# A change to a kernel

A Trainium2 kernel in Tile. Each change is traced through the code before it is run; then its result is given, and at the end why.

## The inputs

From the reference program:

~~~python
D_MODEL = 1024
BATCH = 1
SEQ = 512
DEPTH = 1
DEC_BATCH = 1
DEC_SEQ = 256
PAST_LEN = 128
D_FF = 2816
D_SSM = D_MODEL // 2
SSM_GROUP = 16
N_SSM_GROUPS = D_SSM // SSM_GROUP
SSM_STATE = 64
N_HEADS = 8
QK_NOPE = 64
QK_ROPE = 32
V_HEAD = 64
D_ATTN = N_HEADS * V_HEAD
Q_RANK = (3 * D_MODEL) // 8
KV_RANK = D_MODEL // 4
D_IN = D_SSM + Q_RANK + KV_RANK + QK_ROPE
D_MIX = D_SSM + D_ATTN
Q_BLOCK = 128
ROPE_THETA = 10000.0
EPS = 1e-6
DT_MIN = 1e-3
DT_MAX = 1e-1
kernel_name = 'hybrid_s5_mla_macaron_encoder'
F32 = jnp.float32
_first_inputs = setup_inputs
_narrow_inputs = setup_inputs
~~~

The reference program's inputs, by name, type and shape:

~~~text
x_prompt: float32 [1, 512, 1024]
x_sample: float32 [1, 256, 1024]
g_ffn1_pre: float32 [1, 1024]
w_ffn1_gate: float32 [1, 1024, 2816]
w_ffn1_up: float32 [1, 1024, 2816]
w_ffn1_down: float32 [1, 2816, 1024]
g_ffn1_post: float32 [1, 1024]
g_mix_pre: float32 [1, 1024]
w_in: float32 [1, 1024, 1184]
lam_re_fwd: float32 [1, 32, 64]
lam_im_fwd: float32 [1, 32, 64]
log_dt_fwd: float32 [1, 32]
b_re_fwd: float32 [1, 32, 64, 16]
b_im_fwd: float32 [1, 32, 64, 16]
c_re_fwd: float32 [1, 32, 16, 64]
c_im_fwd: float32 [1, 32, 16, 64]
lam_re_bwd: float32 [1, 32, 64]
lam_im_bwd: float32 [1, 32, 64]
log_dt_bwd: float32 [1, 32]
b_re_bwd: float32 [1, 32, 64, 16]
b_im_bwd: float32 [1, 32, 64, 16]
c_re_bwd: float32 [1, 32, 16, 64]
c_im_bwd: float32 [1, 32, 16, 64]
d_skip: float32 [1, 512]
w_glu: float32 [1, 512, 512]
b_glu: float32 [1, 512]
g_ssm_out: float32 [1, 512]
g_q: float32 [1, 384]
w_uq: float32 [1, 384, 768]
g_kv: float32 [1, 256]
w_ukv: float32 [1, 256, 1024]
g_att_out: float32 [1, 512]
w_out: float32 [1, 1024, 1024]
g_mix_post: float32 [1, 1024]
g_ffn2_pre: float32 [1, 1024]
w_ffn2_gate: float32 [1, 1024, 2816]
w_ffn2_up: float32 [1, 1024, 2816]
w_ffn2_down: float32 [1, 2816, 1024]
g_ffn2_post: float32 [1, 1024]
~~~

## The kernel

This version passes the check below. Parts that the changes do not touch are left out, as marked.

~~~python
from itertools import chain
from contextlib import ExitStack, contextmanager, nullcontext
import numpy as np
import concourse.bass as bass
import concourse.tile as tile
from concourse import mybir
F32 = mybir.dt.float32
F32R = mybir.dt.float32r
AF = mybir.ActivationFunctionType
ALU = mybir.AluOpType
AX = mybir.AxisListType
PSUM = bass.MemoryType.PSUM
D = 1024
DFF = 2816
NT = 768
NJ = 8
EPS = 1e-6
NTILE = NT // 128
NPAIR = DFF // 256
HALF = NT // 2
RUNS = [(64 * j, 64 * j + 64, 0, j) for j in range(NJ)] + [(512 + 32 * j, 544 + 32 * j, 1, j) for j in range(NJ)]
SEQ = (slice(0, 512), slice(512, 768))
def half(i):
    return slice(HALF * i, HALF * i + HALF)
PACE = (2.0, 0.3)
KPACE = 1.1
BACK = 27
WOUT = (35, 36, 37, 38)
AHEAD = 3
ENGINES = {str(getattr(mybir.EngineType, n)) for n in ("PE", "DVE", "Activation", "Pool")}
class Kernel:
    N6, N4, N2 = 20, 15, 6
    def __init__(self, tc, A, outs):
        self.tc, self.nc, self.A, self.outs = tc, tc.nc, A, outs
        self.credit, self.latest = 0, {}
        self.turns, self.free = [0, 0], False
    def s6(self, name, shape, dtype=F32):
        return self.pool.tile([128, *shape], dtype, tag="s6", name=name, bufs=self.N6)
    def w4(self, name, shape, dtype=F32R):
        return self.pool.tile([128, *shape], dtype, tag="w4", name=name, bufs=self.N4)
    def t2(self, name, shape, dtype=F32):
        return self.pool.tile([128, *shape], dtype, tag="t2", name=name, bufs=self.N2)
    def load(self, src, shape, name="raw", tile=None):
        t = (tile or self.w4)(name, shape, F32)
        self.loaded = self.nc.sync.dma_start(t, src)
        return t
    def late(self, dst, src):
        order = mybir.DependencyInfo(mybir.DependencyClass.NoSync, mybir.DependencyReason.DATA)
        i = self.nc.sync.dma_start(dst, src)
        self.tc.add_manual_dep(i.ins, self.loaded.ins.name, order, reason="late")
    def big(self, name, shape):
        return self.pool.tile([128, *shape], F32, tag="a24", name=name, bufs=1)
    def bank(self, tag, shape, name):
        return self.ps.tile(shape, F32, tag=tag, name=name, bufs={"gu": 4, "dn": 2, "bg": 2}[tag])
    def gu(self, shape, name="ps"):
        self.turns[0] += 1
        return self.bank("bg" if self.free and self.turns[0] % 5 == 0 else "gu", shape, name)
    def dn(self, shape, name="ps"):
        self.turns[1] += 1
        return self.bank("bg" if self.free and self.turns[1] % 3 == 0 else "dn", shape, name)
    def bg(self, shape, name="ps"):
        return self.bank("bg", shape, name)
    def split(self, hi, lo, src, eng=None):
        self.nc.scalar.copy(hi, src)
        (eng or self.nc.vector).tensor_tensor(lo, src, hi.bitcast(F32), op=ALU.subtract)
    def opnd(self, src, eng=None):
        t = self.w4("w", [2, 4, 128])
        self.split(t[:, 0], t[:, 1], src, eng)
        return t[:, 0], t[:, 1]
    def wrow(self, src):
        h, l = (self.w4("w", [1024]) for _ in range(2))
        self.split(h, l, src)
        return h, l
    def prod(self, ps, A, B, start, stop):
        for k in range(4):
            first = start and k == 0
            self.nc.tensor.matmul(ps, A[0][:, k, :], B[0][:, k, :], start=first, stop=False, skip_group_check=True)
            self.nc.tensor.matmul(ps, A[0][:, k, :], B[1][:, k, :], start=False, stop=False, skip_group_check=True)
            self.nc.tensor.matmul(ps, A[1][:, k, :], B[0][:, k, :], start=False, stop=stop and k == 3, skip_group_check=True)
    def chain(self, ps, pairs):
        for i, (lh, ll, rh, rl) in enumerate(pairs):
            last = i == len(pairs) - 1
            self.nc.tensor.matmul(ps, lh, rh, start=i == 0, stop=False)
            self.nc.tensor.matmul(ps, lh, rl, start=False, stop=False)
            self.nc.tensor.matmul(ps, ll, rh, start=False, stop=last)
    def runs(self, x, t, drams):
        which, n, j0 = (0, 2, 2 * t) if t < 4 else (1, 4, 4 * t - 16)
        rows, k = drams[which][0].rearrange("(k j) d -> j k d", j=NJ), 128 // n
        return [(rows[j0 + i], x[k * i : k * i + k]) for i in range(n)]
    def load_x(self, x, t, drams):
        for src, dst in self.runs(x, t, drams):
            self.nc.sync.dma_start(dst, src)
    def store_x(self, drams, x, t, ch):
        for dst, src in self.runs(x, t, drams):
            self.nc.sync.dma_start(dst[:, ch], src)
    def bcast(self, t, name):
        self.nc.sync.dma_start(t, self.A[name][0, :].partition_broadcast(128))
        return t
    def rms_factor(self, ss, n):
        nc = self.nc
        r = self.small.tile([128, 1], F32, tag="r", name="r", bufs=4)
        if len(ss) > 1:
            nc.gpsimd.tensor_tensor(ss[0], ss[0], ss[1], op=ALU.add)
        nc.gpsimd.tensor_scalar(r, ss[0], 1.0 / n, EPS, op0=ALU.mult, op1=ALU.add)
        nc.gpsimd.tensor_tensor(r, r, self.mhalf, op=ALU.pow)
        return r
    def sumsq(self, src, junk):
        ss = self.small.tile([128, 1], F32, tag="ss", name="ss", bufs=4)
        self.nc.scalar.activation(junk, src, AF.Square, accum_out=ss)
        return ss
    def rms_cols(self, S, n, name):
        nc = self.nc
        ps = self.dn([128, 8], "ps_r")
        for t in range(NTILE):
            nc.tensor.matmul(ps[:, t : t + 1], S[:, 128 * t : 128 * t + 128], self.ones, start=True, stop=True)
        r = self.small.tile([128, NTILE], F32, name=name)
        nc.vector.tensor_scalar(r, ps[:, :NTILE], 1.0 / n, EPS, op0=ALU.mult, op1=ALU.add)
        nc.gpsimd.tensor_tensor(r, r, self.mhalf.broadcast_to([128, NTILE]), op=ALU.pow)
        return r
    def normed(self, xn, x, g, spare):
        r = self.rms_factor([self.sumsq(x, spare)], D)
        self.nc.vector.scalar_tensor_tensor(xn, x, r, g, op0=ALU.mult, op1=ALU.mult)
    def turn(self, xn, t, bl, bank=None):
        nh, c = t // 3, slice(128 * (t % 3), 128 * (t % 3) + 128)
        banks = []
        for kh in range(2):
            if (kh, nh) not in bl["B"]:
                bl["B"][kh, nh] = tuple(self.s6(f"B{kh}{nh}{z}", [4, HALF], F32R) for z in "hl")
            banks.append((bank or self.dn)([128, 4, 128], "ps_t"))
            for k in range(4):
                self.nc.tensor.transpose(banks[kh][:, k, :], xn[:, (4 * kh + k) * 128 : (4 * kh + k + 1) * 128], self.ident)
        def done():
            for kh, ps in enumerate(banks):
                hi, lo = bl["B"][kh, nh]
                self.split(hi[:, :, c], lo[:, :, c], ps)
        return done
    def rows(self, acc, produce, g_post, residual, store, g_pre=None, bl=None):
        X, Y, last = {}, {}, NTILE - 1
        stt, pool = self.nc.vector.scalar_tensor_tensor, self.nc.gpsimd
        for s in range(NTILE + (0 if bl is None else 4)):
            t, u = s - 1, s - 2 if bl is not None else -1
            turning = -1 if bl is None else s - 3 if s <= NTILE else s - 4 if s > NTILE + 1 else -1
            with self.in_order():
                if s < NTILE:
# ... lines 145 to 153 left out
                if turning >= 0:
                    turned = self.turn(Y.pop(turning), turning, bl)
                if 0 <= t < NTILE:
                    stt(Y[t], acc[:, t, :], r_t, g_post, op0=ALU.mult, op1=ALU.mult)
                    pool.tensor_tensor(X[t], X[t], Y[t], op=ALU.add)
                    store(X[t], t, slice(0, D))
                if 0 <= u < NTILE:
                    stt(Y[u], X[u], r_u, g_pre, op0=ALU.mult, op1=ALU.mult)
                if turning >= 0:
                    turned()
                if s < NTILE:
                    done()
                    done = produce(s, 1)
                    if bl is None and s == last:
                        ss = []
                        for h in range(2):
                            ch = slice(512 * h, 512 * h + 512)
                            if h:
                                done()
                            Y[h] = self.s6("y", [512])
                            ss.append(self.sumsq(acc[:, s, ch], Y[h]))
                        r = self.rms_factor(ss, D)
                        for h, eng in enumerate((pool, self.nc.vector)):
                            ch = slice(512 * h, 512 * h + 512)
                            stt(Y[h], acc[:, s, ch], r, g_post[:, ch], op0=ALU.mult, op1=ALU.mult)
                            eng.tensor_tensor(X[s][:, ch], X[s][:, ch], Y[h], op=ALU.add)
# ... lines 180 to 184 left out
    def in_order(self):
        traced = self.nc.cur_bb.bb.instructions
        n = len(traced)
        yield
        order = mybir.DependencyInfo(mybir.DependencyClass.NoSync, mybir.DependencyReason.DATA)
        for i in traced[n:]:
            e = str(i.engine)
            if e in ENGINES:
                if self.latest.get(e):
                    self.tc.add_manual_dep(i, self.latest[e], order, reason="in order")
                self.latest[e] = i.name
    def combos(self, bl, out):
        def whole(kh, nh, eng):
            f = self.s6(f"F{kh}{nh}", [4, HALF])
            hi, lo = bl["B"][kh, nh]
            eng.tensor_tensor(f, hi.bitcast(F32), lo.bitcast(F32), op=ALU.add)
            return f
        def parts(name, src, eng):
            out[name] = h, l = tuple(self.s6(name + z, [4, HALF], F32R) for z in "hl")
            self.nc.scalar.copy(h, src)
            eng.tensor_tensor(l, src, h.bitcast(F32), op=ALU.subtract)
# ... lines 206 to 226 left out
    def group(self, last, calls):
        for n, call in enumerate(calls):
            i = call()
            if n == 0 and last is not None:
                order = mybir.DependencyInfo(mybir.DependencyClass.NoSync, mybir.DependencyReason.DATA)
                self.tc.add_manual_dep(i.ins, last.ins.name, order, reason="one group at a time in a bank")
        return i
    def behind(self, steps, count=1):
        traced = self.nc.cur_bb.bb.instructions
        n = len(traced)
        last = {}
        for i in traced[max(0, n - 400) :]:
            last[str(i.engine)] = i.name
        self.credit += count
        while self.credit >= 1:
            self.credit -= 1
            next(steps, None)
        order = mybir.DependencyInfo(mybir.DependencyClass.NoSync, mybir.DependencyReason.DATA)
        for i in traced[n:]:
            if str(i.engine) in last:
                self.tc.add_manual_dep(i, last[str(i.engine)], order, reason="background")
    def ffn(self, bl, wnames, way_out, n_plain, feed, lead, background=iter(()), read=lambda nh: None):
        nc, A = self.nc, self.A
        tt, stt = nc.vector.tensor_tensor, nc.vector.scalar_tensor_tensor
        wv = {m: A[n][0].rearrange("(h k p) f -> h p k f", h=2, p=128) for m, n in zip("gu", wnames)}
        wd = A[wnames[2]][0]
        B = bl["B"]
# ... lines 254 to 256 left out
        def load_m(m, q, tile=None):
            raws[m, q] = [self.load(wv[m][kh][:, :, 256 * q : 256 * q + 256], [4, 256], tile=tile) for kh in range(2)]
        def load_d(q):
            for f in (2 * q, 2 * q + 1):
                raws["d", f] = self.load(wd[128 * f : 128 * f + 128, :], [D])
        def cut(raw, i):
            return raw[:, :, 128 * i : 128 * i + 128]
        def gate_done(hs, i, nh, ps):
            nc.scalar.activation(hs[:, i, half(nh)], ps, AF.Silu)
        def up_done(hs, q, i, nh, ps):
            s = hs[:, i, half(nh)]
            tt(s, s, ps, op=ALU.mult)
            if (2 * q + i) not in hid:
                hid[2 * q + i] = self.s6("hid", [2, NT], F32R)
            h = hid[2 * q + i]
            self.split(h[:, 0, half(nh)], h[:, 1, half(nh)], s)
        def plain(q):
            ops = {}
            def get(m, i):
                ops[m, i] = [self.opnd(cut(raws[m, q][kh], i), start if m == "g" and q == 0 else None) for kh in range(2)]
# ... lines 277 to 350 left out
        def row_of(qs):
# ... lines 352 to 356 left out
            acc = state["acc"]
            def product(t, dh, bank):
                c, sl = slice(128 * t, 128 * t + 128), slice(512 * dh, 512 * dh + 512)
                ps = bank([128, 512], "ps_d")
                self.chain(ps, [(hid[f][:, 0, c], hid[f][:, 1, c], w[0][:, sl], w[1][:, sl]) for f, w in zip(fs, ws)])
                def done():
                    if first:
                        nc.scalar.copy(acc[:, t, sl], ps)
                    else:
                        tt(acc[:, t, sl], acc[:, t, sl], ps, op=ALU.add)
                return done
            return acc, product
        def down(q, side=background):
            product = row_of([q])[1]
            for t in range(NTILE):
                for dh in range(2):
                    product(t, dh, self.dn)()
                    if side is background:
                        self.behind(side, PACE[1])
                if side is not background:
                    next(side, None)
        read(0)
        load_m("g", 0)
        T, Q = {}, NPAIR - 1
        for q in range(NPAIR):
# ... lines 382 to 398 left out
            U = self.s6("U", [2, 2, HALF])
# ... lines 400 to 409 left out
        for _ in background:
            pass
        acc, product = row_of([Q - 1, Q])
        return way_out(acc, lambda t, dh: product(t, dh, lambda *a: self.bank("gu", *a)))
    def exp(self, new, x):
        nc = self.nc
        y, c = new("e_y"), new("e_c")
        nc.gpsimd.tensor_tensor(y, self.euler.broadcast_to([128, 32]), x, op=ALU.pow)
        e32 = float(np.float32(np.e))
        nc.vector.tensor_scalar(c, x, -(float(np.log(np.float64(e32))) - 1.0), 1.0, op0=ALU.mult, op1=ALU.add)
        nc.vector.tensor_tensor(y, y, c, op=ALU.mult)
        return y
    def cmul(self, t, o, a, b, eng):
        eng.tensor_tensor(t, a[1], b[1], op=ALU.mult)
        eng.tensor_tensor(o[0], a[0], b[0], op=ALU.mult)
        eng.tensor_tensor(o[0], o[0], t, op=ALU.subtract)
        eng.tensor_tensor(t, a[0], b[1], op=ALU.mult)
        eng.tensor_tensor(o[1], a[1], b[0], op=ALU.mult)
        eng.tensor_tensor(o[1], o[1], t, op=ALU.add)
    def ssm_setup(self):
        nc, A = self.nc, self.A
        dirs = (("fwd", slice(0, 64)), ("bwd", slice(64, 128)))
        dma = nc.sync.dma_start
        tt, ts, stt = nc.vector.tensor_tensor, nc.vector.tensor_scalar, nc.vector.scalar_tensor_tensor
        sm = self.s6("ssm_s", [48, 32])
        used = [0]
        def new(_, k=1):
            used[0] += k
            v = sm[:, used[0] - k : used[0], :]
            return v[:, 0, :] if k == 1 else v
        tA, tC = self.s6("ssm_a", [1536]), self.s6("ssm_c", [1088])
        Bm = tA[:, :1024].rearrange("p (g r c) -> p g r c", r=2, g=32)
        QW = [z.rearrange("p (g r i) -> p g r i", g=32, r=2) for z in (tA[:, 1024:], self.t2("ssm_q", [512]))]
        PW = tC[:, :576].rearrange("p (r m g) -> p r m g", r=2, g=32)
        q = [tC[:, 576 + 256 * x : 832 + 256 * x].rearrange("p (i g) -> p i g", i=8) for x in range(2)]
        nat = self.t2("lam_nat", [2, 128])
        ldt = new("ldt")
        for d, s in dirs:
            for ri, p in enumerate(("re", "im")):
                dma(nat[:32, ri, s], A[f"lam_{p}_{d}"][0])
                dma(Bm[s, :, ri, :], A[f"b_{p}_{d}"][0].rearrange("g p c -> p g c"))
            dma(ldt[s, :], A[f"log_dt_{d}"][0, :].partition_broadcast(64))
        for _ in range(4):
            yield
        ps = self.bg([128, 2, 32], "ps_lam")
        for ri in range(2):
            nc.tensor.transpose(ps[:, ri, :], nat[:32, ri, :], self.ident[:32, :32])
        lre, lim = new("lre"), new("lim")
        nc.vector.tensor_copy(lre, ps[:, 0, :])
# ... lines 459 to 463 left out
        tt(ar, lre, dt, op=ALU.mult)
        tt(ai, lim, dt, op=ALU.mult)
        E = self.exp(new, ar)
# ... lines 467 to 471 left out
        ts(n, n, -magic, None, op0=ALU.add)
        left, first = 2 * np.pi, True
        for bits in (8, 8, 8, 24):
            e = 2.0 ** (bits - 1 - np.floor(np.log2(left)))
            c = np.floor(left * e) / e
            stt(r, n, -float(c), ai if first else r, op0=ALU.mult, op1=ALU.add)
            left, first = left - c, False
        lim_pi = float(np.nextafter(np.float32(np.pi), np.float32(0)))
        ts(r, r, lim_pi, -lim_pi, op0=ALU.min, op1=ALU.max)
# ... lines 481 to 484 left out
        tt(cs, cs, cs, op=ALU.mult)
# ... lines 486 to 493 left out
        tt(den, lre, lre, op=ALU.mult)
        tt(t0, lim, lim, op=ALU.mult)
        tt(den, den, t0, op=ALU.add)
        nc.vector.reciprocal(den, den)
        tt(fr, nr, lre, op=ALU.mult)
        tt(t0, ni, lim, op=ALU.mult)
        tt(fr, fr, t0, op=ALU.add)
        tt(fr, fr, den, op=ALU.mult)
        tt(fi, ni, lre, op=ALU.mult)
        tt(t0, nr, lim, op=ALU.mult)
        tt(fi, fi, t0, op=ALU.subtract)
        tt(fi, fi, den, op=ALU.mult)
# ... lines 506 to 516 left out
        yield
        for h, order in ((slice(0, 64), slice(None, None, -1)), (slice(64, 128), slice(None))):
            for r in range(2):
                for x, sign in ((0, 1.0), (1, 2.0 * r - 1)):
                    ts(QW[x][h, :, r, :].rearrange("p g i -> p i g"), q[x][h, order, :], sign, None, op0=ALU.mult)
        yield
        tB, tD = self.s6("ssm_b", [2, 528]), self.s6("ssm_d", [1152])
        fx = new("fx", 4).rearrange("p (x r) g -> p x g r", x=2)
        for r in range(2):
            ts(fx[:, 0, :, r], fr, 1.0, None, op0=ALU.mult)
            ts(fx[:, 1, :, r], fi, 2.0 * r - 1, None, op0=ALU.mult)
        fB, fT = (z.rearrange("p r (g c) -> p g r c", c=16) for z in (tB[:, :, :512], tD[:, :1024].rearrange("p (r x) -> p r x", r=2)))
        spread = [fx[:, x, :, :, None].broadcast_to([128, 32, 2, 16]) for x in range(2)]
        nc.vector.memset(tB[:, :, 512:], 0.0)
        tt(fB, Bm, spread[0], op=ALU.mult)
        tt(fT[:, :, ::-1, :], Bm, spread[1], op=ALU.mult)
        tt(fB, fB, fT, op=ALU.add)
        dma(self.dB, tB)
        yield
        tD = self.s6("ssm_d", [1152])
        PX = [tD[:, 576 * x : 576 * x + 576].rearrange("p (g r i) -> p g r i", g=32, r=2) for x in range(2)]
        for x in range(2):
            for r in range(2):
                sign = -1.0 if x and r else 1.0
                ts(PX[x][0:64, :, r, :].rearrange("p g i -> p i g"), PW[0:64, x], sign, None, op0=ALU.mult)
                ts(PX[x][64:128, :, r, :].rearrange("p g i -> p i g"), PW[64:128, x, ::-1, :], sign, None, op0=ALU.mult)
            yield
        dma(self.dP, tD)
        W = {}
        for b in range(17):
            if b < 16:
                W[b] = self.t2("ssm_w", [512])
                self.product(W[b], self.t2("ssm_t", [512]), Bm, QW, 2 * b, 8)
                yield
            if b:
                ps, w = self.bg([128, 4, 128], "ps_m"), W.pop(b - 1)
                for x in range(4):
                    nc.tensor.transpose(ps[:, x, :], w[:, 128 * x : 128 * x + 128], self.ident)
                stg = self.t2("ssm_stg", [4, 128])
                nc.scalar.copy(stg, ps)
                dma(self.dM[:, 2 * b - 2 : 2 * b].rearrange("p g r n -> p (g r) n"), stg)
                yield
    def product(self, out, tmp, a, b, g0, n):
        tt = self.nc.vector.tensor_tensor
        wide = [128, 4, n, 16]
        a = a[:, g0 : g0 + 2].rearrange("p g r c -> p (g r) c")[:, :, None, :].broadcast_to(wide)
        b0, b1 = (z[:, g0 : g0 + 2].rearrange("p g r i -> p (g r) i")[:, :, :, None].broadcast_to(wide) for z in b)
        to = lambda z: z.rearrange("p (x i c) -> p x i c", x=4, c=16)
        tt(to(out), a, b0, op=ALU.mult)
        tt(tmp.rearrange("p (g r n) -> p g r n", g=2, r=2)[:, :, ::-1, :], a, b1, op=ALU.mult)
        tt(out, out, tmp, op=ALU.add)
    def ssm_back(self):
        nc, A = self.nc, self.A
        dma = nc.sync.dma_start
        tt, stt = nc.vector.tensor_tensor, nc.vector.scalar_tensor_tensor
        tB, tD = self.s6("ssm_b", [1024]), self.s6("ssm_d", [1152])
        CT = tB.rearrange("p (g r c) -> p g r c", r=2, g=32)
        PX = [tD[:, 576 * x : 576 * x + 576].rearrange("p (g r i) -> p g r i", g=32, r=2) for x in range(2)]
        dma(tD, self.dP)
        craw = self.s6("craw", [2, 4, 128])
        for ri, p in enumerate(("re", "im")):
            for d, s in (("fwd", slice(0, 64)), ("bwd", slice(64, 128))):
                dma(craw[:, ri, :, s], A[f"c_{p}_{d}"][0].rearrange("(b g) c p -> (g c) b p", b=4))
        dsk = self.small.tile([64, 16], F32, name="dsk")
        nc.gpsimd.memset(dsk, 0.0)
        for q_ in range(2):
            dma(dsk[32 * q_ : 32 * q_ + 16, :], A["d_skip"][0].rearrange("(b q c) -> q c b", q=2, c=16)[q_])
        mask = self.small.tile([64, 16], F32, name="mask")
        dma(mask, A["c_mask"])
        yield
        for ri in range(2):
            ps = self.bg([128, 4, 128], "ps_c")
            for b in range(4):
                nc.tensor.transpose(ps[:, b, :], craw[:, ri, b, :], self.ident)
            nc.scalar.copy(CT[:, :, ri, :], ps.rearrange("p b (g c) -> p (b g) c", c=16))
        yield
        def matrices(b):
            t = self.s6("ssm_w", [1488])
            v = {"b": b, "CL": t[:, :576].rearrange("p (g r i c) -> p g r i c", g=2, r=2, c=16),
                 "fB": t[:, 1152:1248].rearrange("p (r x) -> p r x", r=2), "KF": t[:64, 1248:1488]}
            dma(v["fB"], self.dB[:, :, 32 * b : 32 * b + 48])
            self.product(t[:, :576], t[:, 576:1152], CT, PX, 2 * b, 9)
            return v
        def outputs(v):
            for s, i0 in ((slice(0, 64), 1), (slice(64, 128), 0)):
                dma(self.dO[s, 2 * v["b"] : 2 * v["b"] + 2].rearrange("p g r n -> p (g r) n"),
                    v["CL"][s, :, :, i0 : i0 + 8, :].rearrange("p g r i c -> p (g r) (i c)"))
        def kernels(v, d):
            s, i0 = ((slice(0, 64), 0), (slice(64, 128), 1))[d]
            b, fB, CL, KF = (v[z] for z in ("b", "fB", "CL", "KF"))
            ps = self.bg([64, 128], "ps_k")
            for g in range(2):
                for x in range(2):
                    nc.tensor.matmul(ps[32 * g : 32 * g + 32, :], fB[s, x, 16 * g : 16 * g + 32],
                                     CL[s, g, x, i0 : i0 + 8, :].rearrange("p i c -> p (i c)"), start=x == 0, stop=x == 1)
            if d == 0:
                nc.scalar.copy(KF[:, 112:240], ps)
                stt(KF[:, 112:128], mask, dsk[:, b : b + 1], KF[:, 112:128], op0=ALU.mult, op1=ALU.add)
            else:
                nc.scalar.copy(KF[:, 0:112], ps[:, 0:112])
                tt(KF[:, 112:128], KF[:, 112:128], ps[:, 112:128], op=ALU.add)
                dma(self.dK[64 * b : 64 * b + 64, :], KF)
        ready = []
        for b in range(17):
            if b < 16:
                ready.append(matrices(b))
            if b:
                v = ready.pop(0)
                outputs(v)
                kernels(v, 0)
                kernels(v, 1)
            yield
    def chunks(self, dram):
        return [(k0, dram[:, a:b].rearrange("(g c) (j k) -> j c g k", c=16, j=NJ)) for k0, a, b in ((0, 0, 512), (64, 512, 768))]
    def mix(self, bl, before):
        nc, A = self.nc, self.A
        tt, ts, stt = nc.vector.tensor_tensor, nc.vector.tensor_scalar, nc.vector.scalar_tensor_tensor
        B = bl["B"]
        w_in = A["w_in"][0].rearrange("(h k p) f -> h p k f", h=2, p=128)
        tok = lambda t: slice(128 * t, 128 * t + 128)
        def columns(c0, n, tile=self.w4):
            raw = [self.load(w_in[kh][:, :, c0 : c0 + 128 * n], [4, 128 * n], tile=tile) for kh in range(2)]
            return ([self.opnd(raw[kh][:, :, 128 * i : 128 * i + 128]) for kh in range(2)] for i in range(n))
        def from_h(op, i, nh, done):
            ps = self.gu([128, HALF])
            for kh in range(2):
                self.prod(ps, op[kh], B[kh, nh], kh == 0, kh == 1)
            done(i, nh, ps)
        uT = [self.s6("uT", [2, NT]) for _ in range(2)]
        U = [self.s6("U", [16, 96]) for _ in range(2)]
        def u_done(i, nh, ps):
            u = uT[i // 2][:, i % 2, half(nh)]
            nc.scalar.copy(u, ps)
            nc.sync.dma_start(self.dU[128 * i : 128 * i + 128, half(nh)], u)
            if i % 2:
                gb = i // 2
                for k0, src in self.chunks(self.dU[256 * gb : 256 * gb + 256, :]):
                    for j in (range(6) if nh == 0 else range(6, 8)) if k0 == 0 else range(8 * nh):
                        q = nc.sync
                        q.dma_start(U[gb][16 * j : 16 * j + 16, :, k0 : k0 + src.shape[3]], src[j])
        cols = columns(0, 2)
        w_u = [next(cols)]
        next(before)
        w_u += [next(cols)]
        more = columns(256, 2, self.s6)
        for i in range(4):
            next(before, None)
            with self.in_order():
                from_h(w_u[i], i, 0, u_done)
                if i < 2:
                    w_u += [next(more)]
        for i in range(4):
            from_h(w_u[i], i, 1, u_done)
        back = self.ssm_back()
        w_q = [*columns(512, 2), *columns(768, 1)]
        XS = self.big("XS", [2, 32, 96])
        for b in range(8):
            raw = self.load(self.dM[:, 4 * b : 4 * b + 4], [4, 2, 128])
            for h in range(2):
                g0 = 4 * b + 2 * h
                ps = self.dn([128, 2, 2, 96], "ps_x")
                for g in range(2):
                    for x in range(2):
                        nc.tensor.matmul(ps[:, g, x, :], raw[:, 2 * h + g, x, :], U[(g0 + g) // 16][:, (g0 + g) % 16, :], start=True, stop=True)
                o = XS[:, :, g0 : g0 + 2, :].rearrange("p r g s -> p g r s")
                nc.scalar.copy(o[0:64, :, :, 1:96], ps[0:64, :, :, 0:95])
                nc.vector.tensor_copy(o[64:128, :, :, 1:64], ps[64:128, :, :, 63:0:-1])
                nc.scalar.copy(o[64:128, :, :, 65:96], ps[64:128, :, :, 95:64:-1])
        nc.gpsimd.memset(XS[:, :, :, 0:65:64], 0.0)
        def recurrence():
            L, step = self.lam8, nc.gpsimd.tensor_tensor
            for s in range(2, 64):
                n = 2 if s < 32 else 1
                cut = lambda v: XS[:, :, :, v : v + 65 : 64] if n == 2 else XS[:, :, :, v : v + 1]
                prev, cur = cut(s - 1), cut(s)
                a, b = (self.small.tile([128, 2, 32, n], F32, tag=z, name=z, bufs=2) for z in ("rec_a", "rec_b"))
                step(a, prev, L[:, 0:1, :, None].broadcast_to([128, 2, 32, n]), op=ALU.mult)
                step(b, prev[:, ::-1], L[:, 1:3, :, None].broadcast_to([128, 2, 32, n]), op=ALU.mult)
                step(a, a, cur, op=ALU.add)
                step(cur, a, b, op=ALU.add)
                yield
        rec = recurrence()
        def steps(n):
            for _ in range(n):
                next(rec, None)
        gq = self.small.tile([128, 3], F32, name="gq")
        self.late(gq, A["g_q"][0].rearrange("(t p) -> p t", p=128))
        qcT = [self.s6("qcT", [2, NT], F32R) for _ in range(3)]
        Sq = self.s6("Sq", [2, NT])
        def q_done(i, nh, ps):
            g, h = gq[:, i : i + 1], half(nh)
            nc.scalar.activation(qcT[i][:, 0, h], ps, AF.Copy, scale=g)
            stt(qcT[i][:, 1, h], ps, g, qcT[i][:, 0, h].bitcast(F32), op0=ALU.mult, op1=ALU.subtract)
            s = 1 if i else 0
            nc.scalar.activation(Sq[:, s, h], ps, AF.Square)
            if s:
                nc.gpsimd.tensor_tensor(Sq[:, 0, h], Sq[:, 0, h], Sq[:, 1, h], op=ALU.add)
            steps(2)
        for nh in range(2):
            for i in range(3):
                from_h(w_q[i], i, nh, q_done)
                self.behind(back, KPACE)
        wk = []
        for k0, n in ((0, 3), (3, 3), (6, 2)):
            raw = self.load(A["w_in"][0].rearrange("(k p) f -> p k f", p=128)[:, k0 : k0 + n, 896:1184], [n, 288])
            h, l = (self.w4("w", [n, 288]) for _ in range(2))
            self.split(h, l, raw)
            wk += [(h[:, i, :], l[:, i, :]) for i in range(n)]
        kvT = [self.s6("kvT", [2, NT], F32R) for _ in range(2)]
        g_kv = self.w4("g_kv", [256], F32)
        self.bcast(g_kv, "g_kv")
        rk = self.w4("ropek", [6, 64], F32)
        nc.sync.dma_start(rk, A["c_ropek"])
        kpe = self.small.tile([128, 6, 32], F32, name="kpe")
        two = lambda z: z.rearrange("p (s x) -> p s x", s=2)
        for t in range(NTILE):
            c = tok(t % 3)
            ps = self.gu([128, 288], "ps_kv")
            self.chain(ps, [(*(z[:, k % 4, c] for z in B[k // 4, t // 3]), *wk[k]) for k in range(8)])
            kv = self.t2("kv", [288])
            r = self.rms_factor([self.sumsq(ps[:, :256], kv[:, :256])], 256)
            stt(kv[:, :256], ps[:, :256], r, g_kv, op0=ALU.mult, op1=ALU.mult)
            tt(kpe[:, t, :], ps[:, 256:], rk[:, t, :32], op=ALU.mult)
            tt(two(kv[:, 256:]), two(ps[:, 256:])[:, ::-1, :], two(rk[:, t, 32:]), op=ALU.mult)
            tt(kpe[:, t, :], kpe[:, t, :], kv[:, 256:], op=ALU.add)
            pt = self.dn([128, 2, 128], "ps_t")
            for x in range(2):
                nc.tensor.transpose(pt[:, x, :], kv[:, 128 * x : 128 * x + 128], self.ident)
                nc.scalar.copy(kvT[x][:, 0, tok(t)], pt[:, x, :])
                tt(kvT[x][:, 1, tok(t)], pt[:, x, :], kvT[x][:, 0, tok(t)].bitcast(F32), op=ALU.subtract)
            self.behind(back, KPACE)
            steps(1)
        rq = self.rms_cols(Sq[:, 0, :], 384, "rq")
        nrq = self.small.tile([128, 6], F32, name="nrq")
# ... lines 751 to 753 left out
        for k in range(3):
            raw = self.load(A["w_uq"][0, 128 * k : 128 * k + 128, :].rearrange("p (h d) -> p h d", h=8), [8, 96])
            h, l = (self.w4("w", [768]) for _ in range(2))
            self.split(*(z[:, :512].rearrange("p (h d) -> p h d", h=8) for z in (h, l)), raw[:, :, :64])
            self.split(*(z[:, 512:].rearrange("p (s h x) -> p s h x", s=2, h=8) for z in (h, l)),
                       raw[:, :, 64:].rearrange("p h (s x) -> p s h x", s=2))
            wq.append((h, l))
        def proj(w, cols, act, done):
            for nh in range(2):
                ps = self.gu([128, HALF])
                self.chain(ps, [(w[k][0][:, cols], w[k][1][:, cols], act[k][:, 0, half(nh)], act[k][:, 1, half(nh)]) for k in range(len(w))])
                done(half(nh), ps)
# ... lines 766 to 769 left out
        for x in range(2):
            def turned(h, ps):
                for y in range(2):
                    tt(rot[x ^ y][:, x, h], ps, ropeq[y][:, h], op=ALU.mult)
            proj(wq, slice(512 + 128 * x, 640 + 128 * x), qcT, turned)
            self.behind(back, 2 * KPACE)
            steps(1)
        for x, op in enumerate((ALU.subtract, ALU.add)):
            r = rot[x][:, 0, :]
            nc.gpsimd.tensor_tensor(r, r, rot[x][:, 1, :], op=op)
            for h in range(8):
                nc.sync.dma_start(qT[h // 2][64 + 16 * x : 80 + 16 * x, h % 2, :], r[16 * h : 16 * h + 16])
        def two_heads(T):
            def done(h, ps):
                nc.scalar.copy(T[0:64, 0, h], ps[0:64])
                nc.scalar.copy(T[0:64, 1, h], ps[64:128])
            return done
        for p in range(4):
            proj(wq, slice(128 * p, 128 * p + 128), qcT, two_heads(qT[p]))
            self.behind(back, 2 * KPACE)
            steps(1)
        wkv = []
        for k in range(2):
            raw = self.load(A["w_ukv"][0, 128 * k : 128 * k + 128, :], [1024])
            h, l = (self.w4("w", [1024]) for _ in range(2))
            by = lambda z: z.rearrange("p (w h d) -> p h w d", w=2, h=8)
            self.split(by(h), by(l), raw.rearrange("p (h w d) -> p h w d", h=8, w=2))
            wkv.append((h, l))
        for nh in range(2):
            pt = self.dn([32, HALF], "ps_kr")
            for i in range(3):
                nc.tensor.transpose(pt[:, tok(i)], kpe[:, 3 * nh + i, :], self.ident)
            for p in range(4):
                nc.scalar.copy(kT[p][64:96, :, half(nh)], pt[:, None, :].broadcast_to([32, 2, HALF]))
        for p in range(4):
            proj(wkv, slice(128 * p, 128 * p + 128), kvT, two_heads(kT[p]))
            steps(1)
        v = [self.s6("v", [3, 512]) for _ in range(2)]
        for t in range(NTILE):
            ps = self.gu([128, 512], "ps_v")
            self.chain(ps, [(kvT[k][:, 0, tok(t)], kvT[k][:, 1, tok(t)], wkv[k][0][:, 512:], wkv[k][1][:, 512:]) for k in range(2)])
            nc.scalar.copy(v[t // 3][:, t % 3, :], ps)
            steps(1)
        for _ in back:
            pass
        kf = self.dK.rearrange("(g q) x -> g q x", q=32)
        Ts, MO = {}, {}
        def fetch(b):
            if b % 2 == 0 and b < 8:
                T = Ts[b // 2] = self.w4("T", [8, 128], F32)
                for i in range(8):
                    o = (7 - i) * 16
                    nc.sync.dma_start(T[16 * i : 16 * i + 16], kf[4 * b : 4 * b + 8, 0:16, o : o + 128].rearrange("g c x -> c g x"))
            if b < 8:
                MO[b] = self.load(self.dO[:, 4 * b : 4 * b + 4], [4, 2, 128])
        cols = {}
        for nm in ("g_ssm_out", "b_glu"):
            cols[nm] = self.small.tile([128, 4], F32, name=nm)
            self.late(cols[nm], A[nm][0].rearrange("(t p) -> p t", p=128))
        self.tc.keep_in_program_order(nc.gpsimd.tensor_scalar(cols["g_ssm_out"], cols["g_ssm_out"], 0.25, None, op0=ALU.mult))
        self.tc.keep_in_program_order(nc.gpsimd.tensor_scalar(cols["b_glu"], cols["b_glu"], 0.5, None, op0=ALU.mult))
        g_att = self.small.tile([128, 512], F32, name="g_att")
        self.late(g_att, A["g_att_out"][0, :].partition_broadcast(128))
        ohl = [[self.s6("ohl", [4, HALF], F32R) for _ in range(2)] for _ in range(2)]
        ra = self.small.tile([128, NTILE], F32, name="ra")
        flip = [0]
        def evac(dst, src):
            flip[0] += 1
            (nc.scalar.copy if flip[0] % 2 else nc.vector.tensor_copy)(dst, src)
        def scores(u):
            t, n, h0, keys = u["t"], u["n"], u["h0"], SEQ[u["t"] // 4]
            ps = self.bank("gu", [128, n, 512 // n], "ps_s")
            for e in range(n):
                h = h0 + e
                nc.tensor.matmul(ps[:, e, :], qT[h // 2][0:96, h % 2, tok(t)], kT[h // 2][0:96, h % 2, keys], start=True, stop=True)
            P = self.t2("P", [n, 512 // n])
            m, nb = (self.small.tile([128, n], F32, tag=z, name=z, bufs=4) for z in ("mx", "nb"))
            nc.vector.tensor_reduce(m, ps, axis=AX.X, op=ALU.max)
            ts(nb, m, nrq[:, t : t + 1], None, op0=ALU.mult)
            if h0 == 0:
                sums[t] = self.small.tile([128, 8], F32, tag="rs_att", name="rs_att", bufs=2)
# ... lines 851 to 854 left out
        def turn(u):
            pt = self.dn([128, 4, 128], "ps_t")
            for k in range(4):
                nc.tensor.transpose(pt[:, k, :], u["P"][:, tok(k)], self.ident)
            u["PT"] = self.w4("PT", [4, 128], F32)
            evac(u["PT"], pt)
        def weigh(u):
            t, n, h0 = u["t"], u["n"], u["h0"]
            keys = range(4) if t < 4 else range(4, 6)
            if h0 == 0:
                po[t] = self.bg([128, 8, 64], "ps_o")
            for e in range(n):
                h = h0 + e
                last[0] = self.group(last[0] if h else None, [
                    lambda i=i, kt=kt: nc.tensor.matmul(po[t][:, h, :], u["PT"][:, e * len(keys) + i, :],
                                                        v[kt // 3][:, kt % 3, 64 * h : 64 * h + 64], start=i == 0, stop=i == len(keys) - 1)
                    for i, kt in enumerate(keys)])
            if h0 + n == 8:
                rs = sums[t]
                nc.vector.reciprocal(rs, rs)
                o = self.w4("o", [8, 64], F32)
                tt(o, po[t], rs[:, :, None].broadcast_to([128, 8, 64]), op=ALU.mult)
                r = self.rms_factor([self.sumsq(o, po[t])], 512)
# ... lines 878 to 880 left out
        def finish(u):
            t, n, h0 = u["t"], u["n"], u["h0"]
            if h0 + n == 8:
                pt = self.dn([128, 4, 128], "ps_t")
                for k in range(4):
                    nc.tensor.transpose(pt[:, k, :], po[t][:, tok(k)], self.ident)
                self.split(*(z[:, :, tok(t % 3)] for z in ohl[t // 3]), pt)
        sums, po, last = {}, {}, [None]
        units = [{"t": t, "n": 1, "h0": h} for t in range(4) for h in range(8)]
        units += [{"t": t, "n": 2, "h0": h} for t in (4, 5) for h in range(0, 8, 2)]
        def attend():
            stages = ((scores, 0), (turn, 2), (weigh, 3), (finish, 6))
            for i in range(len(units) + stages[-1][1]):
                for f, lag in stages:
                    if 0 <= i - lag < len(units):
                        f(units[i - lag])
                yield
        def ssm_out():
            for b in range(AHEAD):
                fetch(b)
            for gb in range(2):
                for x in range(2):
                    s = slice(16 * gb, 16 * gb + 16)
                    rev = self.s6("rev", [16, 96])
                    nc.scalar.copy(rev[64:128, :, 0:64], XS[64:128, x, s, 63::-1])
                    nc.scalar.copy(rev[64:128, :, 64:96], XS[64:128, x, s, 95:63:-1])
                    nc.vector.tensor_copy(XS[64:128, x, s, :], rev[64:128])
                    yield
            for b in range(8):
# ... lines 910 to 913 left out
                for g in range(4):
                    ops = [(Ts[b // 2][:, 4 * (b % 2) + g, :], U[b // 4][:, (g0 + g) % 16, :])]
                    ops += [(MO[b][:, g, x, :], XS[:, x, g0 + g, :]) for x in range(2)]
                    before = self.group(before, [
                        lambda n=n, op=op: nc.tensor.matmul(ps[:, g, :], *op, start=n == 0, stop=n == 2) for n, op in enumerate(ops)])
                if b % 4 == 0:
                    yy = self.s6("yy", [16, 96])
                x1 = yy[:, 4 * (b % 4) : 4 * (b % 4) + 4, :]
                x2 = self.t2("gt", [4, 96])
                nc.scalar.copy(x1, ps)
                nc.scalar.activation(x2, ps, AF.Square)
                nc.gpsimd.tensor_scalar(x2, x2, 0.044715, 1.0, op0=ALU.mult, op1=ALU.add)
                tt(x2, x2, x1, op=ALU.mult)
                nc.scalar.activation(x2, x2, AF.Tanh, scale=float(np.sqrt(2 / np.pi)))
                stt(x1, x2, 1.0, x1, op0=ALU.add, op1=ALU.mult)
                if b % 4 == 3:
                    dst = self.dY[16 * g0 - 192 : 16 * g0 + 64, :].rearrange("(g c) (j k) -> j c g k", c=16, j=NJ)
# ... lines 931 to 933 left out
        way_back, wo = ssm_out(), []
        for i, _ in enumerate(attend()):
            steps(1)
            if i == BACK - 1:
# ... lines 938 to 943 left out
    def w_out(self, r0, n=4):
        return [self.wrow(self.load(self.A["w_out"][0, r0 + 128 * k : r0 + 128 * k + 128, :], [D])) for k in range(n)]
    def mix_out(self, ohl, ra, cols, wo, res, out_x2, bl):
        nc, A = self.nc, self.A
        tt, ts, stt = nc.vector.tensor_tensor, nc.vector.tensor_scalar, nc.vector.scalar_tensor_tensor
        tok = lambda t: slice(128 * t, 128 * t + 128)
        m = self.big("m", [NTILE, D])
        def proj(vs, ws, dh):
            ps = self.bank("gu", [128, 512], "ps_o")
            c = slice(512 * dh, 512 * dh + 512)
            self.chain(ps, [(*vs[k], ws[k][0][:, c], ws[k][1][:, c]) for k in range(4)])
            return c, ps
# ... lines 956 to 994 left out
        g_mix, g_pre = (self.bcast(self.w4("g", [D], F32), n) for n in ("g_mix_post", "g_ffn2_pre"))
        def product(t, dh):
            c, ps = proj([[vhl[k][:, i, tok(t)] for i in range(2)] for k in range(4)], wo, dh)
            if not rs:
                rs.append(self.rms_cols(Sv[:, 0, :], 512, "rs"))
            return lambda: stt(m[:, t, c], ps, rs[0][:, t : t + 1], m[:, t, c], op0=ALU.mult, op1=ALU.add)
        return self.rows(m, product, g_mix, lambda x, t: nc.sync.dma_start(x, res[tok(t), :]),
                         lambda x, t, ch: nc.sync.dma_start(out_x2[tok(t), ch], x), g_pre, bl)
    def run(self):
# ... lines 1004 to 1006 left out
        self.dM, self.dO = dr("dM", [128, 32, 2, 128]), dr("dO", [128, 32, 2, 128])
        self.dB, self.dP = dr("dB", [128, 2, 528]), dr("dP", [128, 1152])
        self.dK, self.dU, self.dY = dr("dK", [1024, 240]), dr("dU", [512, NT]), dr("dY", [512, NT])
        with ExitStack() as st:
            self.small = st.enter_context(tc.tile_pool(name="small", bufs=1))
            self.pool = st.enter_context(tc.tile_pool(name="pool", bufs=1))
            self.ps = st.enter_context(tc.tile_pool(name="ps", bufs=1, space=PSUM))
            const = lambda name, shape: self.small.tile([128, *shape], F32, name=name)
# ... lines 1015 to 1018 left out
            X = A["x_prompt"], A["x_sample"]
            tok = lambda t: slice(128 * t, 128 * t + 128)
            gain = lambda name: self.bcast(self.w4("g", [D], F32), name)
            def half_gain(name):
                g = gain(name)
                nc.gpsimd.tensor_scalar(g, g, 0.5, None, op0=ALU.mult)
                return g
            bl1, bl2, bl3 = ({"B": {}} for _ in range(3))
            xs, g1 = [], []
            def read(nh):
                for t in range(3 * nh, 3 * nh + 3):
                    xs.append(self.s6("x", [D]))
                    self.load_x(xs[t], t, X)
                    if t == 0:
                        g1.append(gain("g_ffn1_pre"))
                        nc.sync.dma_start(self.ident, A["c_ident"])
            def feed():
                def step(*fs):
                    with self.in_order():
                        for f, t in fs:
                            if f:
                                self.turn(xs[t], t, bl1, self.gu)()
                            else:
                                self.normed(xs[t], xs[t], g1[0], self.w4("squares", [D], F32))
# ... lines 1043 to 1046 left out
                for fs in (((0, 4),), ((1, 3), (0, 5)), ((1, 4),), ((1, 5),)):
                    step(*fs)
                    yield
            def out1(acc, product):
                g_post, g_pre = half_gain("g_ffn1_post"), gain("g_mix_pre")
                return self.rows(acc, product, g_post, lambda x, t: self.load_x(x, t, X),
                                 lambda x, t, ch: nc.sync.dma_start(x1D[tok(t), ch], x), g_pre, bl2)
            def out2(acc, product):
                return self.rows(acc, product, half_gain("g_ffn2_post"), lambda x, t: nc.sync.dma_start(x, x2D[tok(t), :]),
                                 lambda x, t, ch: self.store_x(self.outs, x, t, ch))
# ... lines 1057 to 1062 left out
INS = ['x_prompt', 'x_sample', 'g_ffn1_pre', 'w_ffn1_gate', 'w_ffn1_up', 'w_ffn1_down', 'g_ffn1_post',
# ... lines 1064 to 1067 left out
OUTS = [(1, 512, 1024), (1, 256, 1024)]
def constants():
# ... lines 1070 to 1077 left out
    mask = np.zeros((64, 16), np.float32)
    for q in range(2):
        mask[32 * q + np.arange(16), np.arange(16)] = 1
    return {
        "c_ident": np.eye(128, dtype=np.float32),
        "c_ropeq": np.ascontiguousarray(np.stack([np.tile(cos.T, (8, 1)), np.tile(sin.T, (8, 1))], 1)),
# ... lines 1084 to 1086 left out
def build(nc, shapes):
    args = {n: nc.dram_tensor(f"in_{n}", s, F32, kind="ExternalInput").ap() for n, s in shapes.items()}
    outs = [nc.dram_tensor(f"out_{i}", s, F32, kind="ExternalOutput").ap() for i, s in enumerate(OUTS)]
    with tile.TileContext(nc, schedule_with_timeline_sim=True) as tc:
        Kernel(tc, args, outs).run()
def kernel(**inputs):
    import concourse.bacc as bacc
    from concourse.bass_utils import run_bass_kernel_spmd
    arrays = {n: np.ascontiguousarray(inputs[n]) for n in INS}
    arrays.update(constants())
    nc = bacc.Bacc("TRN2", target_bir_lowering=False, num_devices=1, dynamic_dma_scratch_size=1024)
    build(nc, {n: a.shape for n, a in arrays.items()})
    r = run_bass_kernel_spmd(nc, [{f"in_{n}": a for n, a in arrays.items()}], core_ids=[0])
    return tuple(r.results[0][f"out_{i}"] for i in range(len(OUTS)))
~~~

## The check

Each version is built for the chip and then run in the instruction-level simulator with its race detector on. The run must end, and the outputs must be finite and agree with the reference within bounds. A version can fail by a data race, a semaphore race, a deadlock, NaN or inf, wrong values, a read of memory that it has not written, or a refusal by the build. The simulator fills memory that was never written with NaN and refuses most reads of bytes that still belong to an earlier tile. Tile gives a tile its slot at its first write; tiles of one tag take their slots in the order in which the code first writes them, while other ready work may be reordered; a deadlock over slots is found when the kernel is built. The race detector takes semaphore waits and drains, with what follows from them, as order. Queue order serves between TensorE's matmuls and transposes, except in the row-tile case below; on another engine it does not order a compute instruction's write after an earlier compute instruction's read, whatever the distance. It also counts as data races, when nothing orders them, two engines on one PSUM bank and 32-partition quadrant, reads included; two matmuls from different row tiles of one tiling mode into one bank and quadrant; and two Pool instructions in which different Q7 cores both read or both write the same 16 partitions, the cores being counted from each operand's start partition. A wait on an engine's compute instruction covers its earlier compute instructions. Most reads of SBUF or PSUM bytes last written under another tensor's name are refused, padding included.

## Change 1, to the kernel above

~~~diff
--- before.py
+++ after.py
@@ -23,7 +23,7 @@
 def half(i):
     return slice(HALF * i, HALF * i + HALF)
 PACE = (2.0, 0.3)
-KPACE = 1.1
+KPACE = 1.3
 BACK = 27
 WOUT = (35, 36, 37, 38)
 AHEAD = 3
@@ -554,7 +554,7 @@
                     nc.tensor.transpose(ps[:, x, :], w[:, 128 * x : 128 * x + 128], self.ident)
                 stg = self.t2("ssm_stg", [4, 128])
                 nc.scalar.copy(stg, ps)
-                dma(self.dM[:, 2 * b - 2 : 2 * b].rearrange("p g r n -> p (g r) n"), stg)
+                nc.scalar.dma_start(self.dM[:, 2 * b - 2 : 2 * b].rearrange("p g r n -> p (g r) n"), stg)
                 yield
     def product(self, out, tmp, a, b, g0, n):
         tt = self.nc.vector.tensor_tensor
@@ -569,9 +569,10 @@
         nc, A = self.nc, self.A
         dma = nc.sync.dma_start
         tt, stt = nc.vector.tensor_tensor, nc.vector.scalar_tensor_tensor
-        tB, tD = self.s6("ssm_b", [1024]), self.s6("ssm_d", [1152])
-        CT = tB.rearrange("p (g r c) -> p g r c", r=2, g=32)
+        CT = self.w4("ssm_ct", [1024], F32).rearrange("p (g r c) -> p g r c", r=2, g=32)
+        fB, tD = self.s6("ssm_b", [2, 528]), self.s6("ssm_d", [1152])
         PX = [tD[:, 576 * x : 576 * x + 576].rearrange("p (g r i) -> p g r i", g=32, r=2) for x in range(2)]
+        dma(fB, self.dB)
         dma(tD, self.dP)
         craw = self.s6("craw", [2, 4, 128])
         for ri, p in enumerate(("re", "im")):
@@ -590,41 +591,35 @@
                 nc.tensor.transpose(ps[:, b, :], craw[:, ri, b, :], self.ident)
             nc.scalar.copy(CT[:, :, ri, :], ps.rearrange("p b (g c) -> p (b g) c", c=16))
         yield
+        CL, PS = {}, {}
         def matrices(b):
-            t = self.s6("ssm_w", [1488])
-            v = {"b": b, "CL": t[:, :576].rearrange("p (g r i c) -> p g r i c", g=2, r=2, c=16),
-                 "fB": t[:, 1152:1248].rearrange("p (r x) -> p r x", r=2), "KF": t[:64, 1248:1488]}
-            dma(v["fB"], self.dB[:, :, 32 * b : 32 * b + 48])
-            self.product(t[:, :576], t[:, 576:1152], CT, PX, 2 * b, 9)
-            return v
-        def outputs(v):
-            for s, i0 in ((slice(0, 64), 1), (slice(64, 128), 0)):
-                dma(self.dO[s, 2 * v["b"] : 2 * v["b"] + 2].rearrange("p g r n -> p (g r) n"),
-                    v["CL"][s, :, :, i0 : i0 + 8, :].rearrange("p g r i c -> p (g r) (i c)"))
-        def kernels(v, d):
-            s, i0 = ((slice(0, 64), 0), (slice(64, 128), 1))[d]
-            b, fB, CL, KF = (v[z] for z in ("b", "fB", "CL", "KF"))
-            ps = self.bg([64, 128], "ps_k")
-            for g in range(2):
+            if b % 2 == 0:
+                w = self.s6("ssm_w", [2, 576])
                 for x in range(2):
-                    nc.tensor.matmul(ps[32 * g : 32 * g + 32, :], fB[s, x, 16 * g : 16 * g + 32],
-                                     CL[s, g, x, i0 : i0 + 8, :].rearrange("p i c -> p (i c)"), start=x == 0, stop=x == 1)
-            if d == 0:
-                nc.scalar.copy(KF[:, 112:240], ps)
-                stt(KF[:, 112:128], mask, dsk[:, b : b + 1], KF[:, 112:128], op0=ALU.mult, op1=ALU.add)
-            else:
-                nc.scalar.copy(KF[:, 0:112], ps[:, 0:112])
-                tt(KF[:, 112:128], KF[:, 112:128], ps[:, 112:128], op=ALU.add)
-                dma(self.dK[64 * b : 64 * b + 64, :], KF)
-        ready = []
-        for b in range(17):
-            if b < 16:
-                ready.append(matrices(b))
-            if b:
-                v = ready.pop(0)
-                outputs(v)
-                kernels(v, 0)
-                kernels(v, 1)
+                    CL[b + x] = w[:, x]
+            self.product(CL[b], self.w4("ssm_t", [576], F32), CT, PX, 2 * b, 9)
+            CL[b] = CL[b].rearrange("p (g r i c) -> p g r i c", g=2, r=2, c=16)
+        def kernels(b):
+            PS[b] = [self.bg([64, 128], "ps_k") for _ in range(2)]
+            for d, (s, i0, o0) in enumerate(((slice(0, 64), 0, 1), (slice(64, 128), 1, 0))):
+                for g in range(2):
+                    for x in range(2):
+                        nc.tensor.matmul(PS[b][d][32 * g : 32 * g + 32], fB[s, x, 32 * b + 16 * g : 32 * b + 16 * g + 32],
+                                         CL[b][s, g, x, i0 : i0 + 8, :].rearrange("p i c -> p (i c)"), start=x == 0, stop=x == 1)
+                dma(self.dO[s, 2 * b : 2 * b + 2].rearrange("p g r n -> p (g r) n"),
+                    CL[b][s, :, :, o0 : o0 + 8, :].rearrange("p g r i c -> p (g r) (i c)"))
+            del CL[b]
+        def together(b):
+            ps, KF = PS.pop(b), self.t2("ssm_kf", [240])[0:64]
+            nc.scalar.copy(KF[:, 128:240], ps[0][:, 16:128])
+            nc.scalar.copy(KF[:, 0:112], ps[1][:, 0:112])
+            stt(KF[:, 112:128], mask, dsk[:, b : b + 1], ps[0][:, 0:16], op0=ALU.mult, op1=ALU.add)
+            tt(KF[:, 112:128], KF[:, 112:128], ps[1][:, 112:128], op=ALU.add)
+            dma(self.dK[64 * b : 64 * b + 64, :], KF)
+        for i in range(16 + 2):
+            for f, lag in ((together, 2), (kernels, 1), (matrices, 0)):
+                if 0 <= i - lag < 16:
+                    f(i - lag)
             yield
     def chunks(self, dram):
         return [(k0, dram[:, a:b].rearrange("(g c) (j k) -> j c g k", c=16, j=NJ)) for k0, a, b in ((0, 0, 512), (64, 512, 768))]
@@ -665,9 +660,10 @@
                 from_h(w_u[i], i, 0, u_done)
                 if i < 2:
                     w_u += [next(more)]
+        back, self.free = self.ssm_back(), False
         for i in range(4):
             from_h(w_u[i], i, 1, u_done)
-        back = self.ssm_back()
+            self.behind(back, KPACE)
         w_q = [*columns(512, 2), *columns(768, 1)]
         XS = self.big("XS", [2, 32, 96])
         for b in range(8):
@@ -812,6 +808,7 @@
             steps(1)
         for _ in back:
             pass
+        self.free = True
         kf = self.dK.rearrange("(g q) x -> g q x", q=32)
         Ts, MO = {}, {}
         def fetch(b):
~~~

### Trace

1. The diff, hunk by hunk.
- `KPACE` 1.1 → 1.3: the pace of `back`.
- The `dM` store of `stg` (tag t2) moves from the Sync queue to the ScalarE queue.
- `CT` moves to a new w4 tile `ssm_ct` [1024]; `fB` becomes a whole s6 tile [2, 528], loaded once from `dB`.
- `matrices`, `kernels` and `together` are rewritten: `ssm_w` s6 [2, 576] per two b, `ssm_t` in w4, two `bg` banks per b, `ssm_kf` in t2, 18 loop trips.
- `back` starts inside the second `from_h(w_u[i], i, 1, u_done)` loop, with `self.free = False`.
- `self.free = True` after `back` is drained.

2. ScalarE DMA. Is it legal and ordered? It is a plain F32 copy, SBUF to DRAM, and ACT is an HWDGE issuer. Its neighbour is `nc.scalar.copy(stg, ps)`, a read-after-write that Tile tracks on `stg`. The later `self.load(self.dM[...])` reads the same tensor as before, with the wait generated by Tile. Closed.

3. Sizes. w4 tiles top out at 4096 B ([1024], [2,4,128]); `ssm_ct` is 4096 B and `ssm_t` 2304 B. s6 tops out at 6144 B; `fB` is 4224 B and `ssm_w` 4608 B. `ssm_kf` is 960 B against t2's 2048 B. No slot grows, so the totals stand.

4. `fB` reads. The columns are `32*b + 16*g : +32`: b=0 gives 0:32 and 16:48, b=7 gives 224:256 and 240:272, b=15, g=1 gives 496:528. The last ends exactly at 528. `ssm_setup` wrote `tB[:, :, 512:]` by memset and stored all of `tB` into `dB`. `dma(fB, self.dB)` writes every byte under the new name before the first matmul.

5. `CL` and `dO`. At even b, `CL[b]` and `CL[b+1]` are the halves of `w`. `product` writes 4·9·16 = 576 columns of the half and 576 of `ssm_t`. In trip i, `kernels(i-1)` runs after `matrices(i-1)` of the previous trip and reads only its own half. (s, i0, o0) = (0:64, 0, 1) and (64:128, 1, 0) match the old `kernels` (0, 1) and `outputs` (1, 0). Values agree.

6. PSUM banks. d=0 uses row tile 0 and d=1 row tile 64. `PS[b]` holds two live tiles, each padded to a bank, so the two row tiles of one b write different banks. g selects quadrant 0 or 1. The Trainium skill, "PSUM — Partial Sum Buffer", states that a starting matmul clears bits only on the quadrants it writes, so the two g groups are independent. In `together`, ScalarE and VectorE both read `ps[0]` and `ps[1]`; Tile serialises two engines on one bank of a tile. On slot reuse, a new tile's first write waits for the release of the old one, which depends on its ScalarE and VectorE readers, which waited on the old matmuls. A row-tile swap on a bank is therefore ordered by semaphores.

7. `together` values. Old: KF[112:240] = ps0, KF[112:128] += mask·dsk, KF[0:112] = ps1[0:112], KF[112:128] += ps1[112:128]. New: KF[128:240] = ps0[16:128], KF[112:128] = mask·dsk + ps0[0:16], then + ps1[112:128]. The result is the same, and all 240 columns of partitions 0:64 are written before the store. `stt` has one PSUM tensor input; `mask` and `dsk` start at partition 0. `tt` has one PSUM input. All operands are legal.

8. `bg` slots (bufs 2). `kernels(b)` takes both slots, and they stay held across a `yield` until `together(b)`, which is written before `kernels(b+1)` in the next trip. Could foreground code need `bg` in between? `gu` and `dn` turn to `bg` only when `self.free`, which is now False from the creation of `back` until `for _ in back: pass`. The next direct use, `po[t]` in `weigh`, comes after that. The two `ps_c` tiles are evacuated in their own step. No cycle arises here.

9. Pacing. `back` has 2 + 18 yields. The `u` loop gives 4·1.3 = 5.2, so 5 steps: loads, `CT`, trips 0–2. The `q` loop adds 7.8, reaching 13 or 12 by float rounding. The `kv` loop adds 7.8, reaching 20.8. So `back` ends during the `kv` loop, and `CT`, `fB` and `tD` are held from the `u` loop to there.

10. w4 slots (15). Does the long-lived `CT` overfill the tag?
- Second `u` loop: `w_u` is 8 tiles. Add `CT` and a transient `ssm_t`: 10.
- `w_q = [*columns(512, 2), *columns(768, 1)]`: 4 raws and 6 operands. The `w_u` tiles free as the `u` matmuls finish, and those need none of these. Peak is 6 + raws + `CT`, at most 11.
- The `dM` raws and `ssm_t` are transient.
- `wk`: 6 tiles (3·288·4 = 3456 B) plus a raw, then `g_kv`, `rk`, `CT`, `ssm_t`: about 11. `w_q` frees after the `q` matmuls, which come earlier in program order.
- `wq` adds 6 plus a raw after the `kv` loop, when `CT` is done or in its last trips.
- `mix_out`'s `g_mix` and `g_pre` come later. From `out1`, `g_post` and `g_pre` live while `before` runs, before `back` starts.
Every printed point stays under 15.

11. s6 slots (20). In the second `u` loop: `B` has 2·2·2 = 8 tiles, `uT` 2, `U` 2, making 12. The `more` raws have been split by then. `back` adds `fB`, `tD`, `craw` and up to two `ssm_w`: 17. Any `X`/`Y` tiles left from `rows` depend on left-out lines; their readers are earlier in program order and wait on nothing from `back`. In the `q` loop: 8 + `U` 2 + `qcT` 3 + `Sq` 1 + `fB`, `tD` 2 + `ssm_w` 2 = 18, with `uT` and `craw` freed. In the `kv` loop `kvT` adds 2: 20. Is that a stall? The new `ssm_w` at even trip i is written after `kernels(i-1)`, the last reader of the previous `w`, so one `ssm_w` slot suffices and the need is 19. The old code needed two constants plus two `ssm_w`, that is 20, with N6 = 20. The count fits. The tiles at lines 766–769 are left out, but `back` has ended by then. `sm` from `ssm_setup` is not counted, since the home of `lam8` is left out; one slot is spare for it.

12. t2 slots (6). `ssm_kf` is transient beside `kv`, ample room.

13. `behind` edges. New instructions get NoSync edges behind the latest earlier instruction of their engine, always in program order, so no cycle forms from them alone. The `dB` and `dP` stores precede `back`, as `ssm_setup` is drained in `ffn` (`for _ in background`); its wiring is left out.

14. Weighing. No fault was found in values, bounds, operands or banks. The riskiest points are the two `bg` banks held across a `yield`, closed by `back, self.free = self.ssm_back(), False`, and the s6 count of 19 of 20 in the `kv` loop, where a slot deadlock at build is possible if left-out tiles are live. The forecast is a pass.

Verdict before the run: it passes the check (chance of passing: 70 in 100).

### Result

The version passed the check.

## Why change 1 passed

A near version failed with a data race:

~~~text
PsumBankConflict: PSUM bank conflict (core 0): PE WRITE(ps_k_5200) and the earlier PE WRITE(ps_k_5200) both use PSUM bank 5, partitions 0-31, and nothing orders them: the earlier instruction is PE instruction #3028 and engine PE is only synchronized with PE instructions through #3014. PSUM collision: two Tensor Engine matmuls from different row tiles (stationary operands at SBUF partitions 0 and 64, tiling mode 64x32) write the same PSUM bank quadrant (partitions 0-31 and 0-31) without ordering. The PE array runs different row tiles of one tiling mode concurrently; on trn2 this is NRT error 1004 (PSUM_COLLISION) at 4 or more fp32 columns per matmul and silently wrong sums at 1-2 columns.
[cut]
~~~

From that version to this one (the hunks that bear on the fault; 2 others are left out):

~~~diff
--- before.py
+++ after.py
@@ -601,9 +601,9 @@
             CL[b] = CL[b].rearrange("p (g r i c) -> p g r i c", g=2, r=2, c=16)
         def kernels(b):
-            PS[b] = self.bg([64, 2, 128], "ps_k")
+            PS[b] = [self.bg([64, 128], "ps_k") for _ in range(2)]
             for d, (s, i0, o0) in enumerate(((slice(0, 64), 0, 1), (slice(64, 128), 1, 0))):
                 for g in range(2):
                     for x in range(2):
-                        nc.tensor.matmul(PS[b][32 * g : 32 * g + 32, d], fB[s, x, 32 * b + 16 * g : 32 * b + 16 * g + 32],
+                        nc.tensor.matmul(PS[b][d][32 * g : 32 * g + 32], fB[s, x, 32 * b + 16 * g : 32 * b + 16 * g + 32],
                                          CL[b][s, g, x, i0 : i0 + 8, :].rearrange("p i c -> p (i c)"), start=x == 0, stop=x == 1)
                 dma(self.dO[s, 2 * b : 2 * b + 2].rearrange("p g r n -> p (g r) n"),
@@ -612,11 +612,11 @@
         def together(b):
             ps, KF = PS.pop(b), self.t2("ssm_kf", [240])[0:64]
-            nc.scalar.copy(KF[:, 128:240], ps[:, 0, 16:128])
-            nc.scalar.copy(KF[:, 0:112], ps[:, 1, 0:112])
-            stt(KF[:, 112:128], mask, dsk[:, b : b + 1], ps[:, 0, 0:16], op0=ALU.mult, op1=ALU.add)
-            tt(KF[:, 112:128], KF[:, 112:128], ps[:, 1, 112:128], op=ALU.add)
+            nc.scalar.copy(KF[:, 128:240], ps[0][:, 16:128])
+            nc.scalar.copy(KF[:, 0:112], ps[1][:, 0:112])
+            stt(KF[:, 112:128], mask, dsk[:, b : b + 1], ps[0][:, 0:16], op0=ALU.mult, op1=ALU.add)
+            tt(KF[:, 112:128], KF[:, 112:128], ps[1][:, 112:128], op=ALU.add)
             dma(self.dK[64 * b : 64 * b + 64, :], KF)
         for i in range(16 + 2):
-            for f, lag in ((matrices, 0), (kernels, 1), (together, 2)):
+            for f, lag in ((together, 2), (kernels, 1), (matrices, 0)):
                 if 0 <= i - lag < 16:
                     f(i - lag)
~~~

The weak place is `kernels(b)`. The change issues the d=0 and d=1 matmuls one after the other, with no evacuation between them. Their operands start at SBUF partitions 0 and 64, so they are different row tiles, and both write PSUM partitions `32 * g : 32 * g + 32`.

The rule is in the message and agrees with the Trainium skill, "PSUM — Partial Sum Buffer": two row tiles of one tiling mode may not write one bank and quadrant without ordering, even in different columns. TensorE queue order does not give that ordering.

The near version had `self.bg([64, 2, 128], "ps_k")`: one tile, 1024 B per partition, one bank, d choosing only the columns. The message names `ps_k_5200` twice, bank 5, partitions 0-31, row tiles 0 and 64, likely the g=0 matmuls of the two directions. At 128 columns the message puts this at error 1004 on trn2.

`PS[b] = [self.bg([64, 128], "ps_k") for _ in range(2)]` gives each direction its own tile, and `together` reads both, so they are live together in separate banks. A reused bank waits for the ScalarE and VectorE reads in `together`. The original was protected by a fresh `ps_k` in each `kernels(v, d)` call. This version on the chip: not run.

The trace in hindsight. Step 6 decided it: one `bg` tile per row tile, with reuse ordered through the readers in `together`. 

Step 9's counts (5.2, 13, 20.8 against 20 yields) assume `self.credit` starts near zero; it carries over from earlier `behind` calls, partly left out. Steps 10 and 11 rested on left-out lines for tiles still live from `rows` and for `sm`, and step 13 on the left-out wiring of `ssm_setup`. The result settles the slots and the order, with no slot deadlock in s6, w4 or `bg` and no race; it does not show the counts of step 9. Step 14 ranked the held banks and the s6 count as riskiest and omitted the row-tile collision, the one fault a run shows nearby.

To carry over. When a change brings matmuls of one tiling mode whose operands start at different SBUF row tiles next to each other on one PSUM quadrant, with nothing ordering them, check that each row tile writes its own PSUM tile or bank; separate columns within one bank of a tile share the bank and quadrant. Then recount the tag's slots, since those tiles are live together.
